# A change to a kernel

A Trainium2 kernel in Tile. Each change is traced through the code before it is run; then its result is given, and at the end why.

## The inputs

From the reference program:

~~~python
D_MODEL = 1024
BATCH = 1
SEQ = 256
DEPTH = 1
CHUNK = 64
EPS = 1e-6
N_BRANCH = 2
CONV_DIM = D_MODEL
CONV_WIDTH = 3
SSM_EXPAND = 2
D_SSM = SSM_EXPAND * D_MODEL
SSM_HEAD_DIM = 64
SSM_HEADS = D_SSM // SSM_HEAD_DIM
SSM_GROUPS = 8
SSM_STATE = 128
SSM_CONV_WIDTH = 4
SSM_CONV_DIM = D_SSM + 2 * SSM_GROUPS * SSM_STATE
DT_MIN = 1e-3
DT_MAX = 1e-1
D_FF = 4 * D_MODEL
N_MOD = 6
HEAD_DIM = 64
FOX_HEADS = 8
DIFF_HEADS = 4
FOX_WIDTH = FOX_HEADS * HEAD_DIM
DIFF_WIDTH = DIFF_HEADS * 2 * HEAD_DIM
MIX_WIDTH = FOX_WIDTH + DIFF_WIDTH
IN_WIDTH = 3 * FOX_WIDTH + FOX_HEADS + 3 * DIFF_WIDTH
D_FF_2 = ((8 * D_MODEL // 3 + 255) // 256) * 256
BLOCK_Q = 128
_drawn_inputs = setup_inputs
def setup_inputs(seed=0):
    out = dict(first_inputs(seed))
    for name, value in second_inputs(seed + 1).items():
        if name != "x":
            out[name + "_2"] = value
    return out
def setup_inputs(seed=0):
    import zlib
    import numpy as np
    out = dict(_drawn_inputs(seed))
    spreads = {}
    factors = {'ssm_conv_b': 8.0,
     'd_skip': 7.037,
     'ssm_norm_w': 3.275,
     'ln1_g_2': 8.0,
     'ln2_g_2': 8.0,
     'b_f_2': 8.0,
     'fox_qk_g_2': 8.0,
     'diff_qk_g_2': 8.0,
     'diff_lam_2': 3.197,
     'diff_norm_g_2': 26.428}
    for name, (base, spread) in spreads.items():
        noise = np.random.default_rng([zlib.crc32(name.encode()), seed]).standard_normal(out[name].shape)
        drawn = base * np.exp(spread * noise) if base else spread * noise
        out[name] = __import__('jax').numpy.asarray(drawn.astype(out[name].dtype))
    for name, factor in factors.items():
        out[name] = (out[name] * factor).astype(out[name].dtype)
    return out
~~~

## The kernel

This version passes the check below. Parts that the changes do not touch are left out, as marked.

~~~python
from contextlib import ExitStack
import concourse.bass as bass
import concourse.tile as tile
from concourse import mybir
from concourse.masks import make_identity
from concourse._compat import with_exitstack
F32 = mybir.dt.float32
F32R = mybir.dt.float32r
AF = mybir.ActivationFunctionType
ALU = mybir.AluOpType
AX = mybir.AxisListType
D = 1024
S = 256
EPS = 1e-6
# ... lines 15 to 20 left out
WH_BUFS = 4
WL_BUFS = 4
# ... lines 23 to 31 left out
def tile_hybrid_blocks(ctx: ExitStack, tc: tile.TileContext, a: dict, out: bass.AP, dbg=None):
    nc = tc.nc
    PSUM = bass.MemoryType.PSUM
    const = ctx.enter_context(tc.tile_pool(name="const", bufs=1))
    raw_p = ctx.enter_context(tc.tile_pool(name="raw", bufs=RAW_BUFS))
    w_p = ctx.enter_context(tc.tile_pool(name="w", bufs=W_BUFS))
# ... lines 38 to 41 left out
    ps_acc = ctx.enter_context(tc.tile_pool(name="psacc", bufs=4, space=PSUM))
    ps_mm = ctx.enter_context(tc.tile_pool(name="psmm", bufs=2, space=PSUM))
# ... lines 44 to 55 left out
    cur = {}
    def phase(name):
        st_ = ExitStack()
        cur["p"] = st_.enter_context(tc.tile_pool(name=name, bufs=1, reuse_waits="tile"))
        return st_
    def lpair(name, dt=F32):
        return cur["p"].tile([128, 2, 256], dt, tag="lp", name=name, bufs=cur["n"])
    def flat(t):
        return t.rearrange("p a b -> p (a b)")
    def split(f, name, mk=None):
        if mk is None:
            h, l, _ = halves(name)
# ... lines 68 to 80 left out
    def do_load():
        i = st["load"]
        ap = units[i][1]
        kk, n = ap.shape[1], ap.shape[2]
# ... lines 85 to 90 left out
    def do_split(part=None):
# ... lines 92 to 96 left out
        if part != 1:
            v = raws.pop(i)
            kk = v.shape[1]
            nn = v.shape[1] * v.shape[2]
            wh = w_p.tile([128, 2048], F32R, tag="wh", name="wh", bufs=WH_BUFS)[:, :nn].rearrange("p (k n) -> p k n", k=kk)
            wl = w_p.tile([128, 2048], F32R, tag="wl", name="wl", bufs=WL_BUFS)[:, :nn].rearrange("p (k n) -> p k n", k=kk)
            for q in range(2):
                sl = slice(q * kk // 2, (q + 1) * kk // 2)
                act(wh[:, sl, :], v[:, sl, :], AF.Copy)
            half_done[i] = (v, wh, wl)
        if part != 0:
            v, wh, wl = half_done.pop(i)
            kk = v.shape[1]
            for q in range(2):
                sl = slice(q * kk // 2, (q + 1) * kk // 2)
                e_ = pool if i < 8 and q == 0 else dve
# ... lines 113 to 128 left out
    def split_by_hand():
        i = st["split"]
        v = raws.pop(i)
        kk, nn = v.shape[1], v.shape[1] * v.shape[2]
        wh = w_p.tile([128, 2048], F32R, tag="wh", name="wh", bufs=WH_BUFS)
        wl = w_p.tile([128, 2048], F32R, tag="wl", name="wl", bufs=WL_BUFS)
# ... lines 135 to 137 left out
        def part(q, eng):
            sl = slice(q * nn // 4, (q + 1) * nn // 4)
# ... lines 140 to 161 left out
        for _, fn in due:
# ... lines 163 to 174 left out
    nhalf = const.tile([128, 8], F32, name="nhalf")
# ... lines 176 to 181 left out
    before = const.tile([128, 128], F32, name="before")
    pool.tensor_scalar(before, tri3[:, 0, :], 1.0, None, op0=ALU.subtract)
    def rstd(ss, n, mul, name):
        ms = const.tile([128, n], F32, tag="ms", name=name + "m", bufs=4)
        rs = const.tile([128, n], F32, tag="rs", name=name + "r", bufs=6)
        dve.tensor_scalar(ms, ss, mul, EPS, op0=ALU.mult, op1=ALU.add)
# ... lines 188 to 200 left out
        ps = aux("adaps")
# ... lines 202 to 205 left out
    def ada_cols_of(blk, sec, rows):
        gate = {1: 0, 2: 2}.get(sec)
# ... lines 208 to 213 left out
        if gate is not None:
            scr = dram_p.tile([2, 512], F32, name=f"gscr{blk}{sec}")
            src = rows.rearrange("(j r) c -> j r c", r=32)[gate : gate + 2, 0, :]
            nc.gpsimd.dma_start(scr, src)
            ada_gate[blk, sec] = scr
    def ada_units(blk, sec):
        w = a["w_ada" if blk == 0 else "w_ada_2"][0]
        def one(k):
            def fn(v):
                if k == 0:
                    ada_acc_start(blk, sec)
                t = acc_tiles[blk, sec]
                for q in range(2):
                    sl = slice(1024 * q, 1024 * q + 1024)
                    dve.scalar_tensor_tensor(t[:, sl], v[:, 0, sl], ada_c[-1][:, 8 * blk + k : 8 * blk + k + 1], t[:, sl],
                                             op0=ALU.mult, op1=ALU.add)
                if k == 7:
                    at(2, lambda: ada_finish(blk, sec))
# ... lines 232 to 243 left out
    for gp in range(4):
        x1_, x2_ = (("gl", 4), ("gl", 5)) if gp == 0 else (("so", 2 * gp - 2), ("so", 2 * gp - 1))
        B_, C_, z0, z1, s0, s1 = ("B", gp), ("C", gp), ("z", 2 * gp), ("z", 2 * gp + 1), ("xs", 2 * gp), ("xs", 2 * gp + 1)
# ... lines 247 to 263 left out
        for _ in range(ada_at.count(idx)):
# ... lines 265 to 281 left out
    for _, c0 in qkv:
# ... lines 283 to 293 left out
    def norm_stats(xt, t, name):
        ss = const.tile([128, 1], F32, tag="ss", name=name + "ss", bufs=4)
        junk = cur["p"].tile([128, D], F32, tag="xn", name="junk", bufs=2)
        act(junk, xt[:, t, :], AF.Square, accum_out=ss)
        return ss
    def to_feature(xn, t, fs, g, sh):
        for kq in range(2):
            ps = aux("tf").rearrange("p (k c) -> p k c", k=4)
            for k in range(4):
                kk = 4 * kq + k
                pe.transpose(ps[:, k, :], xn[:, kk * 128 : (kk + 1) * 128], ident)
            for k in range(4):
                kk = 4 * kq + k
                dst = fs[kk // 2][:, kk % 2, t * 128 : (t + 1) * 128]
# ... lines 308 to 317 left out
    def mod_cols(blk, which, ln):
        if which == 1:
            sh = ada_cols[blk, 0][:, 0:2, :]
            sc = ada_cols[blk, 0][:, 2:4, :]
        else:
            sh = ada_cols[blk, 1][:, 2:4, :]
# ... lines 324 to 327 left out
    NS = 6
# ... lines 329 to 332 left out
    for i, src in enumerate((a["c"][0], a["c_2"][0], a["ln1"][0], a["b_ada"][0, 0:1024], a["b_ada"][0, 1024:2048])):
# ... lines 334 to 346 left out
    r1 = cur["p"].tile([96, 128], F32, tag="r1", name="r1")
# ... lines 348 to 402 left out
    first = [ps_mm.tile([128, 2, 256], F32, tag="mm", name="first") for _ in range(2)]
    first += [ps_acc.tile([128, 2, 256], F32, tag="acc", name="first") for _ in range(NS - 2)]
    gs0 = const.tile([128, 2, 8], F32, name="gs0")
    ac0 = {}
    KP = 5
# ... lines 408 to 417 left out
    def part0(p):
        a0.pop((p, 0))
        v, t = a0.pop((p, 1)), ac0.pop(p)
        ps = aux("adaps")
        for g in range(4):
            l_, r_ = (crep[:, g, :], v[:, KP + g - 4]) if g < 3 else (ones32, t)
# ... lines 424 to 429 left out
        ps = aux("adacs")
# ... lines 431 to 441 left out
        act(f, f, AF.Identity, scale=gs0[:, 1, k : k + 1], bias=gs0[:, 0, k : k + 1])
# ... lines 443 to 446 left out
    def high_w(k):
        v = raws.pop(k)
        wh, wl = (w_p.tile([128, 2048], F32R, tag=n_, name=n_, bufs=4)[:, :1536].rearrange("p (k n) -> p k n", k=3)
                  for n_ in ("wh", "wl"))
        for sl in (slice(1, 3), slice(0, 1)):
            act(wh[:, sl, :], v[:, sl, :], AF.Copy)
        splits[k] = (wh, wl, v)
    def low_w(k):
        wh, wl, v = splits[k]
        for sl in (slice(1, 3), slice(0, 1)):
# ... lines 457 to 460 left out
        for _ in range(n):
            pe.matmul(first[NS - 1].rearrange("p a b -> p (a b)")[:, :256], ident, tri3.rearrange("p a b -> p (a b)")[:, :256],
                      start=True, stop=True)
    def prod0(k, n):
        wh, wl = splits[k]
# ... lines 466 to 473 left out
    uh, ul, _ = zip(*[halves("u") for _ in range(4)])
    n1 = [rstd(norm_stats(x0, t, "n1"), 1, 1.0 / D, "n1") for t in range(2)]
    xns = [scaled(x0, t, n1[t]) for t in range(2)]
    acc0(0, 0)
    acc0(0, 1)
    for t in range(2):
        for kq in range(2):
            ps = aux("tf").rearrange("p (k c) -> p k c", k=4)
            for k in range(4):
                kk = 4 * kq + k
# ... lines 484 to 552 left out
        for dst, src in later_smalls:
# ... lines 554 to 572 left out
    def xk(tiles):
        return lambda k: tiles[k // 2][:, k % 2, :]
    def ws_wide(w, xq, nk, name):
        wh, wl = w
        ps = [ps_mm.tile([128, 2, 256], F32, tag="mm", name=name), aux(name + "j").rearrange("p (i c) -> p i c", i=2)]
# ... lines 578 to 586 left out
    def gather(ps, dst):
        for j in range(2):
            act(dst[:, j, :], ps[j][:, 1, :], AF.Copy)
            dve.tensor_tensor(dst[:, j, :], ps[j][:, 0, :], dst[:, j, :], op=ALU.add)
        return dst
    def ws_unit(w, ps, xh, xl, nk):
        wh, wl = w
        for j in range(2):
            for n, (ww, xx) in enumerate(((wh, xh), (wh, xl), (wl, xh))):
                for k in range(nk):
                    pe.matmul(ps[:, j, :], ww[:, k, j * 128 : (j + 1) * 128], xx(k),
# ... lines 598 to 603 left out
    def small_proj(us, w, name):
        ps = aux(name)
        for k in range(8):
            g = k % 4
            pe.matmul(ps[32 * g : 32 * g + 32, :S], w[:, k, :], xk(us)(k), start=(k < 4), stop=(k >= 4), skip_group_check=True)
        return ps
    def small_sum(part, n, name):
        ps = aux(name)[:, :64].rearrange("p (t n) -> p t n", t=2)
# ... lines 612 to 614 left out
    def tiles(n, name):
        t = flat(cur["p"].tile([128, 2, 256], F32, tag=cur["tmp"], name=name, bufs=cur["n"]))
        return [t[:, 64 * i : 64 * i + 2 * n].rearrange("p (t n) -> p t n", t=2) for i in range(6)]
    def log1p_exp_neg_abs(v, e, d, z, p, q):
        dve.scalar_tensor_tensor(e, v, -1.0, v, op0=ALU.mult, op1=ALU.min)
        act(e, e, AF.Exp)
        dve.tensor_scalar(d, e, 2.0, None, op0=ALU.add)
# ... lines 622 to 627 left out
        for k in (6, 4, 2):
            dve.scalar_tensor_tensor(p, p, LOGC[k], e, op0=ALU.add, op1=ALU.mult)
            dve.scalar_tensor_tensor(q, q, LOGC[k - 1], d if k == 2 else e, op0=ALU.add, op1=ALU.mult)
        dve.scalar_tensor_tensor(p, p, LOGC[0], q, op0=ALU.add, op1=ALU.add)
        dve.tensor_tensor(p, p, z, op=ALU.mult)
    def cums(tok, n, name, ct, scr):
# ... lines 634 to 639 left out
        ch = flat(cur["p"].tile([128, 2, 256], F32, tag=cur["tmp"], name=name + "ch", bufs=cur["n"]))[:n, :S]
        act(ch, pc[:n, 256:512], AF.Copy)
        nc.gpsimd.dma_start(scr, ch)
    def spread(gen, n=1):
        for _ in range(n):
# ... lines 645 to 651 left out
    def do_dt():
        ps = small_proj(us, wdt, "dtps")
# ... lines 654 to 656 left out
        ps = small_sum(part, 32, "dtsum")
        v, e, d, z, p, q = tiles(32, "dt")
        dve.tensor_tensor(v, ps, both(small[:, 0, :]), op=ALU.add)
# ... lines 660 to 662 left out
        dve.scalar_tensor_tensor(dtt, p, 2.0, v, op0=ALU.mult, op1=ALU.add)
# ... lines 664 to 667 left out
    e_p = cur["p"]
    cur["n"] = 17
    cur["tmp"] = "lp"
# ... lines 671 to 677 left out
    def xbc_evac(ps, tile0, dst):
# ... lines 679 to 681 left out
        ps = c
        for j in range(2):
            ti = tile0 + j
            act(v[:, j, :], ps[:, j, :], AF.Identity, scale=cwx[:, 96 + ti : 97 + ti], bias=cbh[:, ti : ti + 1])
        for j in range(2):
            ti = tile0 + j
            for d in range(1, 4):
                wc = cwx[:, 32 * (3 - d) + ti : 32 * (3 - d) + ti + 1]
                dve.scalar_tensor_tensor(v[:, j, d:], ps[:, j, : S - d], wc, v[:, j, d:], op0=ALU.mult, op1=ALU.add)
        th = lpair("th")
        act(th, v, AF.Tanh)
        dve.scalar_tensor_tensor(dst, th, 1.0, v, op0=ALU.add, op1=ALU.mult)
    def ssd1(g):
        bt = b_t[g // 2][:, g % 2, :]
        ct = c_t[g // 2][:, g % 2, :]
        ps = aux("scps")
# ... lines 698 to 706 left out
        for j in range(2):
            e = e_p.tile([128, 2, 384], F32, tag="E", name="E", bufs=4)
            for h in range(2):
                hh = 4 * g + 2 * j + h
                act(e[:, h, 0:256], r[:, 2 * j + h, :], AF.Relu, scale=-1.0, bias=cumt[:, 0, hh : hh + 1])
                act(e[:, h, 256:384], r[:, 2 * j + h, 128:256], AF.Relu, scale=-1.0, bias=cumt[:, 1, hh : hh + 1])
            act(e, e, AF.Exp, scale=-1.0)
            es.append(e)
# ... lines 715 to 724 left out
    def ssd2(g, m, xd):
        ps = aux("yps").rearrange("p (j t) -> p j t", j=2)
# ... lines 727 to 735 left out
        for j in range(2):
            dve.scalar_tensor_tensor(y[:, j, :], x[:, j, :], skc[:, 2 * g + j : 2 * g + j + 1], ps[:, j, :],
                                     op0=ALU.mult, op1=ALU.add)
# ... lines 739 to 741 left out
    def ssd3(g, y2):
        ps = aux("y2t").rearrange("p (t f) -> p t f", t=2)
# ... lines 744 to 746 left out
        ss = const.tile([128, 2], F32, tag="ss2", name="ss2", bufs=2)
        y3 = lpair("y3")
        for t in range(2):
            act(y3[:, t, :], ps[:, t, :], AF.Square, accum_out=ss[:, t : t + 1])
        rs = rstd(ss, 2, 1.0 / (4 * 256), "yn")
        for t in range(2):
            act(y3[:, t, :], ps[:, t, :], AF.Copy, scale=rs[:, t : t + 1])
        at(2, lambda: ssd4(g, y3))
    def ssd4(g, y3):
        ps = aux("y3t").rearrange("p (j t) -> p j t", j=2)
# ... lines 757 to 760 left out
        for j in range(2):
            w = nwh[:, 2 * g + j : 2 * g + j + 1]
            act(h[:, j, :], ps[:, j, :], AF.Copy, scale=w)
            dve.scalar_tensor_tensor(l[:, j, :], ps[:, j, :], w, h[:, j, :].bitcast(F32), op0=ALU.mult, op1=ALU.subtract)
# ... lines 765 to 767 left out
    m_h, m_l = [], []
    gl_p, am_p = [], []
    for idx, (kind, i) in enumerate(plan_a):
# ... lines 771 to 780 left out
        if kind == "so":
            if not ssm_acc:
                ssm_acc = [ps_acc.tile([128, 2, 256], F32, tag="acc", name="ssmacc") for _ in range(4)]
            wh, wl = w
            for q in range(4):
                for j in range(2):
                    for k in range(2):
                        n0 = (2 * q + j) * 128
                        a_h, a_l = wh[:, k, n0 : n0 + 128], wl[:, k, n0 : n0 + 128]
                        xh, xl = yh_t[i][:, k, :], yl_t[i][:, k, :]
                        for n, (l_, r_) in enumerate(((a_h, xh), (a_h, xl), (a_l, xh))):
                            pe.matmul(ssm_acc[q][:, j, :], l_, r_,
                                      start=(i == 0 and j == 0 and k == 0 and n == 0),
                                      stop=(i == 7 and j == 1 and k == 1 and n == 2), skip_group_check=True)
            if i == 7:
                for q in range(4):
                    m = lpair("m")
                    dve.scalar_tensor_tensor(m, gl_t.pop(4 + q), 1.0, ssm_acc[q], op0=ALU.add, op1=ALU.mult)
                    dve.tensor_tensor(m, m, a_t.pop(q), op=ALU.add)
                    h, l = split(m, "m")
                    m_h.append(h)
                    m_l.append(l)
            tick()
            continue
        if idx < 6:
            ps = first[idx]
        elif idx not in (6, 7, 8, 10) and idx < 18:
# ... lines 808 to 812 left out
        elif kind == "co":
            ws_unit(w, ps, xk(yc_h), xk(yc_l), 8)
        else:
            ws_unit(w, ps, xk(uh), xk(ul), 8)
        if kind in ("B", "C", "xs"):
            dst = lpair(kind)
            xbc_evac(ps, {"B": 16, "C": 24, "xs": 0}[kind] + 2 * i, dst)
            {"B": b_t, "C": c_t, "xs": xs_t}[kind][i] = dst
            if kind == "xs" and i in z_t:
                at(1, lambda g=i: ssd1(g))
        elif kind == "z":
            th = lpair("zth")
            act(th, ps, AF.Tanh, scale=0.5)
            zz = lpair("zz")
            dve.scalar_tensor_tensor(zz, th, 1.0, ps, op0=ALU.add, op1=ALU.mult)
# ... lines 828 to 830 left out
        elif kind == "cc":
# ... lines 832 to 834 left out
        elif kind == "cx":
# ... lines 836 to 839 left out
            for j in range(2):
                ti = 2 * i + j
                act(v[:, j, :], pr_[:, j, :], AF.Copy, scale=cw[:, 16 + ti : 17 + ti])
                for d in (1, 2):
                    wc = cw[:, 8 * (2 - d) + ti : 8 * (2 - d) + ti + 1]
                    dve.scalar_tensor_tensor(v[:, j, d:], pr_[:, j, : S - d], wc, v[:, j, d:], op0=ALU.mult, op1=ALU.add)
            cc_t["v"] = v
        elif kind == "cb":
            y = lpair("yc")
            dve.tensor_tensor(y, ps, cc_t.pop("v"), op=ALU.mult)
            yc_h[i], yc_l[i] = split(y, "yc", lpair)
        elif kind == "gl":
            if i >= 2 and i % 2 == 0:
                gl_p[:] = pairs("glth", 2)
            th = gl_p[i % 2] if i >= 2 else lpair("glth")
            act(th, ps, AF.Tanh, scale=0.5)
            gl_t[i] = th
        elif kind == "co":
            if i == 0:
                am_p[:] = pairs("am", 2)
            t = am_p[i] if i < 2 else lpair("am")
            dve.scalar_tensor_tensor(t, gl_t.pop(i), 1.0, ps, op0=ALU.add, op1=ALU.mult)
            a_t[i] = t
# ... lines 863 to 875 stand in the diff
        return [[ps_acc.tile([128, 512], F32, tag="acc", name="tmacc") for _ in range(2)] for _ in range(2)]
    def bphase(name):
        st_ = ExitStack()
        cur["b"] = st_.enter_context(tc.tile_pool(name=name, bufs=1, reuse_waits="tile"))
        return st_
    def gate_rows(blk, sec):
        g = xt_p.tile([128, D], F32, tag="row", name="gate", bufs=2)
        nc.gpsimd.dma_start(g, ada_gate[blk, sec].rearrange("j c -> (j c)").partition_broadcast(128))
        return g
    def tiny(n, name):
        return const.tile([128, n], F32, tag="tiny", name=name, bufs=16)
    def residual(accs, t, gate, x):
        for c in range(2):
            sl = slice(c * 512, (c + 1) * 512)
            tmp = cur["b"].tile([128, 512], F32, tag="rtmp", name="rtmp", bufs=2)
            dve.tensor_tensor(tmp, accs[t][c], gate[:, sl], op=ALU.mult)
            (pool if c == 0 else dve).tensor_tensor(x[:, t, sl], tmp, x[:, t, sl], op=ALU.add)
            yield c, sl
    def square_sum(src, name):
        junk = cur["b"].tile([128, 512], F32, tag="junk", name="junk", bufs=1)
# ... lines 896 to 1028 stand in the diff
        w2, w3 = [get(3), get(3)], []
# ... lines 1030 to 1040 stand in the diff
        for k in range(2 * n):
            pe.transpose(pt[:, k, :], f[:, k * 128 : (k + 1) * 128], ident)
        for i, (h, l) in enumerate(his):
            ts = slice(t * 128, (t + 1) * 128)
            act(h[:, :, ts], pt[:, 2 * i : 2 * i + 2, :], AF.Copy)
            dve.tensor_tensor(l[:, :, ts], pt[:, 2 * i : 2 * i + 2, :], h[:, :, ts].bitcast(F32), op=ALU.subtract)
    xt_p = ctx.enter_context(tc.tile_pool(name="xtok", bufs=1, side="right", reuse_waits="tile"))
    x = xt_p.tile([128, 2, D], F32, name="x")
    nc.sync.dma_start(x, a["x"][0].rearrange("(t p) d -> p t d", p=128))
    bph = bphase("b1")
    gate = gate_rows(0, 1)
    dve.tensor_scalar(gate, gate, 0.5, None, op0=ALU.mult)
    accs = new_acc()
    for i in range(2):
# ... lines 1055 to 1062 stand in the diff
    gate = gate_rows(0, 2)
    fnb = xt_p.tile([128, D], F32, tag="row", name="fnb", bufs=2)
    nc.sync.dma_start(fnb, a["final_norm"].partition_broadcast(128))
    accs = new_acc()
    hid = {}
    def down(i, n):
        h, l = hid.pop(i)
        tm_unit(get(), accs, lambda k: h[:, k, :], lambda k: l[:, k, :], 0, i == 0, i == n - 1)
        tick()
    for i in range(2):
        hid[i] = (lpair("hidh", F32R), lpair("hidl", F32R))
    for t in range(2):
        ps = up_ps[t]
        r, f = flat(lpair("r")), flat(lpair("f"))
        act(r, ps, AF.Relu)
        dve.tensor_tensor(f, r, r, op=ALU.mult)
        to_hid(f, t, [hid[0], hid[1]])
    tick()
    for i in range(2, 16):
        r = gather(ws_wide(get(), u2q, 8, "up"), lpair("r"))
        dve.scalar_tensor_tensor(r, r, 0.0, r, op0=ALU.max, op1=ALU.mult)
        hid[i] = split(r, "hid", lpair)
        tick()
# ... lines 1086 to 1100 stand in the diff
        part = cur["b"].tile([128, 512], F32, tag="junk", name="fgpart", bufs=1)[:, :S]
        act(part, ps[:, :S], AF.Copy)
        return part
    def forget(part):
        ps = small_sum(part, 8, "fgsum")
        v, e, d, z, p, q = (const.tile([128, 2, 8], F32, name=f"fg{i}") for i in range(6))
        dve.tensor_tensor(v, ps, both(bf), op=ALU.add)
        log1p_exp_neg_abs(v, e, d, z, p, q)
        dve.tensor_scalar(v, v, 0.0, None, op0=ALU.min)
        dve.scalar_tensor_tensor(ftok, p, -2.0, v, op0=ALU.mult, op1=ALU.add)
    fs, u3h, u3l, _ = boundary(fns[0], gate, x, 1, 1, col("ln1g2", 8), fns[1], fnb, (forget_part, forget))
    ph.close()
    tick()
    bph.close()
    ada_st.close()
    gate = gate_rows(1, 1)
    ph = phase("attn")
    at_p = cur["p"]
    cur["n"] = 6
    cur["tmp"] = "sm"
# ... lines 1121 to 1128 left out
    dve.tensor_reduce(lsum, lp, axis=AX.X, op=ALU.add)
    act(lsum, lsum, AF.Exp)
    dve.tensor_scalar(lam, lsum[:, 1:2], -1.0, LAM_INIT, op0=ALU.mult, op1=ALU.add)
    dve.tensor_tensor(lam, lam, lsum[:, 0:1], op=ALU.add)
# ... lines 1133 to 1141 left out
    def fox_bias(half):
        rb = nb["rb"]
        for h in range(4 * half, 4 * half + 4):
            dve.scalar_tensor_tensor(nb0[h % 2][:, h // 2, :], rb[:, h, 0:128], fct[:, 0, h : h + 1], fmask[:, 128:256],
                                     op0=ALU.subtract, op1=ALU.subtract)
            dve.scalar_tensor_tensor(rb[:, h, :], rb[:, h, :], fct[:, 1, h : h + 1], fmask,
                                     op0=ALU.subtract, op1=ALU.subtract)
    qkT, vtok = {}, {}
    def norm_qk(nm, ps, t):
        qn = at_p.tile([128, 512], F32, tag="qn", name="qn", bufs=3)
        act(qn, ps, AF.Square)
        ss = const.tile([128, 8], F32, tag="ss8", name="ss8", bufs=2)
        dve.tensor_reduce(ss, qn.rearrange("p (h d) -> p h d", h=8), axis=AX.X, op=ALU.add)
        rs = rstd(ss, 8, 1.0 / 64, "qk")
        dve.tensor_tensor(qn.rearrange("p (h d) -> p h d", h=8), ps.rearrange("p (h d) -> p h d", h=8),
                          rs.unsqueeze(2).to_broadcast([128, 8, 64]), op=ALU.mult)
        gi = {"fq": 0, "fk": 1, "dq": 2, "dk": 3}[nm]
        dst = qkT[nm]
        def tr():
# ... lines 1161 to 1163 left out
            act(dst[:, :, t * 128 : (t + 1) * 128], pt, AF.Copy, scale=gq[:, gi : gi + 1])
        at({"dq": 2, "dk": 2, "fq": 1, "fk": 2}[nm], tr)
    mx_h, mx_l = {}, {}
    def soft(q, k, p0, n, qt, bias):
        w = 128 if qt == 0 else 256
        pss = [aux("lg").rearrange("p (n w) -> p n w", w=w) for _ in range(2)]
        for i in range(n):
            for e in range(2):
                sl = slice(64 * e, 64 * e + 64)
                pe.matmul(pss[e][:, i, :], q[sl, p0 + i, qt * 128 : (qt + 1) * 128], k[sl, p0 + i, 0:w], start=True, stop=True)
        res = []
        for e in range(2):
            s = at_p.tile([128, 512], F32, tag="sm", name="sm", bufs=6).rearrange("p (n w) -> p n w", w=w)
            dve.scalar_tensor_tensor(s, pss[e], 0.125, bias(e), op0=ALU.mult, op1=ALU.subtract)
# ... lines 1178 to 1180 left out
            for i in range(n):
                act(s[:, i, :], s[:, i, :], AF.Exp, bias=mx[:, i : i + 1], accum_out=sm[:, i : i + 1])
            r = const.tile([128, n], F32, tag="rsum", name="rsum", bufs=10)
            dve.reciprocal(r, sm)
            res.append((s, r))
        return res
# ... lines 1187 to 1195 left out
    def fox_soft(key, p0, n, qt):
        bias = (lambda e: nb0[e]) if qt == 0 else (lambda e: nb["rb"][:, 2 * p0 + e : 2 * (p0 + n) : 2, :])
        sr = soft(qkT["fq"], qkT["fk"], p0, n, qt, bias)
        for s_, r_ in sr:
            dve.tensor_tensor(s_, s_, r_.unsqueeze(2).to_broadcast(list(s_.shape)), op=ALU.mult)
        fsm[key] = [s_ for s_, _ in sr]
    def fox_av(hp):
        v, s0, s1 = vtok["fv"], fsm[0], fsm[1 + hp]
        mx_h[hp], mx_l[hp], _ = halves("mx")
        for i in range(2):
            p = 2 * hp + i
            o = ps_mm.tile([128, 512], F32, tag="mm", name="fo")
            pts = [transposed(s0[e][:, p, :], s1[e][:, i, :], "fpt") for e in range(2)]
# ... lines 1209 to 1216 left out
            hh, ll = mx_h[hp][:, i, :], mx_l[hp][:, i, :]
            act(hh, o[:, :256], AF.Copy)
            dve.tensor_tensor(ll, o[:, :256], hh.bitcast(F32), op=ALU.subtract)
    dout = {}
    dmap = {}
    def diff_bias():
# ... lines 1223 to 1225 left out
        for h in range(4):
            dve.scalar_tensor_tensor(dbias[:, h, :], dist, 2.0 ** (-8.0 * (h + 1) / 4), fmask, op0=ALU.mult, op1=ALU.subtract)
        dmap["bias"] = dbias
    def maps(h0, n, qt):
        w = 128 if qt == 0 else 256
        (s1, r1_), (s2, r2_) = soft(qkT["dq"], qkT["dk"], h0, n, qt, lambda e: dmap["bias"][:, h0 : h0 + n, 256 - w :])
        dve.tensor_scalar(r2_, r2_, lam, None, op0=ALU.mult)
        for i in range(n):
            dve.tensor_scalar(s2[:, i, :], s2[:, i, :], r2_[:, i : i + 1], None, op0=ALU.mult)
            dve.scalar_tensor_tensor(s1[:, i, :], s1[:, i, :], r1_[:, i : i + 1], s2[:, i, :],
                                     op0=ALU.mult, op1=ALU.subtract)
        dmap[qt, h0] = s1
    def diff_av(t, hp):
# ... lines 1239 to 1241 left out
        for i in range(2):
# ... lines 1243 to 1247 left out
            ts = at_p.tile([128, 384], F32, tag="pts", name="dpts", bufs=3)
            act(ts[:, : 128 * (t + 1)], pt[:, : 128 * (t + 1)], AF.Copy)
            for k in range(t + 1):
                pe.matmul(dout[t][:, h, :], ts[:, k * 128 : (k + 1) * 128], v[k][:, 128 * h : 128 * h + 128],
                          start=(k == 0), stop=(k == t))
    def diff_out(t):
        if t == 0:
            for hp in range(2):
                mx_h[2 + hp], mx_l[2 + hp], _ = halves("mx")
        o = dout[t]
        ss = const.tile([128, 4], F32, tag="ss4", name="ss4", bufs=2)
        on = at_p.tile([128, 4, 128], F32, tag="qn", name="on", bufs=3)
        for h in range(4):
            act(on[:, h, :], o[:, h, :], AF.Square, accum_out=ss[:, h : h + 1])
        rs = rstd(ss, 4, 1.0 / 128, "dn")
        dve.tensor_tensor(on, o, rs.unsqueeze(2).to_broadcast([128, 4, 128]), op=ALU.mult)
# ... lines 1264 to 1266 left out
        for hp in range(2):
            hh = mx_h[2 + hp][:, :, t * 128 : (t + 1) * 128]
            ll = mx_l[2 + hp][:, :, t * 128 : (t + 1) * 128]
            act(hh, pt[:, 2 * hp : 2 * hp + 2, :], AF.Copy, scale=dng)
            dve.scalar_tensor_tensor(ll, pt[:, 2 * hp : 2 * hp + 2, :], dng, hh.bitcast(F32), op0=ALU.mult, op1=ALU.subtract)
    T = {}
    for i, (nm, v_) in enumerate((
            ("bias", 2), ("cum", 3),
            ("m0", 5), ("m1", 6), ("m2", 7),
# ... lines 1276 to 1278 left out
            ("s0", 11), ("s1", 11))):
        T[nm] = v_
    at(T["bias"], diff_bias)
    at(T["cum"], lambda: cums(ftok, 8, "fcum", fct, fscr))
    at(T["m0"], lambda: maps(0, 4, 0))
    at(T["m1"], lambda: maps(0, 2, 1))
    at(T["m2"], lambda: maps(2, 2, 1))
    at(T["a00"], lambda: diff_av(0, 0))
    at(T["a01"], lambda: diff_av(0, 1))
    at(T["o0"], lambda: diff_out(0))
    at(T["a10"], lambda: diff_av(1, 0))
    at(T["rb"], load_rb)
    at(T["a11"], lambda: diff_av(1, 1))
    at(T["nb0"], lambda: fox_bias(0))
    at(T["nb1"], lambda: fox_bias(1))
    at(T["o1"], lambda: diff_out(1))
    at(T["s0"], lambda: fox_soft(0, 0, 4, 0))
    at(T["s1"], lambda: fox_soft(1, 0, 2, 1))
    QB = 25
    for qi, (nm, _) in enumerate(qkv):
        if qi == 0:
            ps = dq_ps
        else:
            ps = [(ps_mm.tile([128, 512], F32, tag="mm", name=nm) if QB >> qi & 1 else
                   ps_acc.tile([128, 512], F32, tag="acc", name=nm)) for _ in range(2)]
# ... lines 1304 to 1310 stand in the diff
            v = [flat(t) for t in pairs(nm, 2)] if nm == "fv" else [
                at_p.tile([128, 512], F32, tag="dv", name=nm, bufs=2) for _ in range(2)]
            for t in range(2):
                act(v[t], ps[t], AF.Copy)
            vtok[nm] = v
        else:
            qkT[nm] = at_p.tile([128, 4, S], F32, tag=nm, name=nm)
            for t in range(2):
                norm_qk(nm, ps[t], t)
        tick()
    accs = new_acc()
    tm_unit(get(), accs, xk(mx_h), xk(mx_l), 4, True, False)
    tick()
    fox_soft(2, 2, 2, 1)
    fox_av(0)
    tm_unit(get(), accs, xk(mx_h), xk(mx_l), 6, False, False)
    tick()
    drain()
    fox_av(1)
# ... lines 1330 to 1337 stand in the diff
    ph = phase("mlp2")
    cur["n"] = 14
    accs = new_acc()
    hid[0] = (lpair("hidh", F32R), lpair("hidl", F32R))
    for t in range(2):
        ps = gu_ps[t]
        tmp = flat(lpair("gu"))
        act(tmp[:, 0:256], ps[:, 0:256], AF.Tanh, scale=0.5)
        dve.scalar_tensor_tensor(tmp[:, 0:256], tmp[:, 0:256], 1.0, ps[:, 0:256], op0=ALU.add, op1=ALU.mult)
        dve.tensor_tensor(tmp[:, 256:512], ps[:, 256:512], tmp[:, 0:256], op=ALU.mult)
        to_hid(tmp[:, 256:512], t, [hid[0]])
    tick()
    for i in range(1, 11):
        w = get()
        v = gather(ws_wide(w, u4q, 8, "gate"), lpair("gv"))
        th = lpair("gth")
        act(th, v, AF.Tanh, scale=0.5)
        sg = lpair("sg")
        dve.scalar_tensor_tensor(sg, th, 1.0, v, op0=ALU.add, op1=ALU.mult)
        tick()
        w = get()
        f = gather(ws_wide(w, u4q, 8, "up2"), lpair("hid"))
        dve.tensor_tensor(f, f, sg, op=ALU.mult)
        hid[i] = split(f, "hid", lpair)
# ... lines 1362 to 1365 left out
    for t in range(2):
        for c, sl in residual(accs, t, gate, x):
            nc.sync.dma_start(out[0, t * 128 : (t + 1) * 128, sl], x[:, t, sl])
# ... lines 1369 to 1374 left out
def kernel(**inputs):
# ... lines 1376 to 1387 left out
    for i, (shape, dtype) in enumerate(_OUTS):
        dt = _mybir.dt.from_np(_np.dtype(dtype))
        outs.append(nc.dram_tensor(f"out_{i}_dram", shape, dt, kind="ExternalOutput").ap())
# ... lines 1391 to 1394 left out
~~~

## The check

Each version is built for the chip and then run in the instruction-level simulator with its race detector on. The run must end, and the outputs must be finite and agree with the reference within bounds. A version can fail by a data race, a semaphore race, a deadlock, NaN or inf, wrong values, a read of memory that it has not written, or a refusal by the build. The simulator fills memory that was never written with NaN and refuses most reads of bytes that still belong to an earlier tile. Tile gives a tile its slot at its first write; tiles of one tag take their slots in the order in which the code first writes them, while other ready work may be reordered; a deadlock over slots is found when the kernel is built.

## Change 1, to the kernel above

~~~diff
--- before.py
+++ after.py
@@ -863,13 +863,13 @@
         tick()
     drain()
     ph.close()
-    def tm_unit(w, accs, xh, xl, k0, first, last, ts=(0, 1)):
+    def tm_unit(w, accs, xh, xl, k0, first, last, ts=(0, 1), cs=(0, 1)):
         wh, wl = w
         for t in ts:
             for kk in range(2):
                 lh, ll = xh(k0 + kk)[:, t * 128 : (t + 1) * 128], xl(k0 + kk)[:, t * 128 : (t + 1) * 128]
                 for n, (l_, ww) in enumerate(((lh, wh), (lh, wl), (ll, wh))):
-                    for c in range(2):
+                    for c in cs:
                         pe.matmul(accs[t][c], l_, ww[:, kk, c * 512 : (c + 1) * 512],
                                   start=(first and kk == 0 and n == 0), stop=(last and kk == 1 and n == 2))
     def new_acc():
@@ -896,133 +896,156 @@
         ss = tiny(1, name)
         act(junk, src, AF.Square, accum_out=ss)
         return ss
-    def mean_eps(ss, name):
-        m0, m1 = tiny(1, name + "0"), tiny(1, name + "1")
-        dve.tensor_scalar(m0, ss[0], 1.0 / D, EPS, op0=ALU.mult, op1=ALU.add)
-        dve.tensor_scalar(m1, ss[1], 1.0 / D, m0, op0=ALU.mult, op1=ALU.add)
-        return m1
     def boundary(last, gate, x, blk, which, ln, first, fnb=None, extra=None):
         g, sh = mod_cols(blk, which, ln)
         fs = pairs("f", 4)
         hs, ls, hl = zip(*[halves("fs") for _ in range(4)])
-        srcs, xns, s1, s2, ms, rss = [None, None], [None, None], [[], []], [[], []], [None, None], [None, None]
-        def res(t, c):
+        srcs, xns, s1, s2, rss, r1s = ([None, None] for _ in range(6))
+        tmps = {}
+        def res(t, c, step):
             sl = slice(c * 512, (c + 1) * 512)
             e_ = pool if c == 0 and t == 1 else dve
-            if c == 0:
-                srcs[t] = x[:, t, :] if fnb is None else cur["b"].tile([128, D], F32, tag="xq", name="xq", bufs=2)
-            tmp = cur["b"].tile([128, 512], F32, tag="rtmp", name="rtmp", bufs=2)
-            dve.tensor_tensor(tmp, accs[t][c], gate[:, sl], op=ALU.mult)
-            e_.tensor_tensor(x[:, t, sl], tmp, x[:, t, sl], op=ALU.add)
-            if fnb is not None:
+            if step == 0:
+                if c == 0:
+                    srcs[t] = x[:, t, :] if fnb is None else cur["b"].tile([128, D], F32, tag="xq", name="xq", bufs=2)
+                    s1[t], s2[t] = tiny(2, "s1"), tiny(2, "s2")
+                tmps[t, c] = cur["b"].tile([128, 512], F32, tag="rtmp", name="rtmp", bufs=2)
+                dve.tensor_tensor(tmps[t, c], accs[t][c], gate[:, sl], op=ALU.mult)
+            elif step == 1:
+                e_.tensor_tensor(x[:, t, sl], tmps[t, c], x[:, t, sl], op=ALU.add)
+            elif fnb is not None:
                 e_.tensor_tensor(srcs[t][:, sl], x[:, t, sl], fnb[:, sl], op=ALU.mult)
         def sq(t, c):
             sl = slice(c * 512, (c + 1) * 512)
-            s1[t].append(square_sum(x[:, t, sl], "s1"))
-            if fnb is not None:
-                s2[t].append(square_sum(srcs[t][:, sl], "s2"))
-        def stat(t):
-            m = mean_eps(s1[t], "m")
-            ms[t] = m
-            if fnb is not None:
-                e0, e1, m = tiny(1, "e0"), tiny(1, "e1"), tiny(1, "me")
-                dve.tensor_scalar(e0, ms[t], EPS, None, op0=ALU.mult)
-                dve.tensor_scalar(e1, s2[t][0], 1.0 / D, e0, op0=ALU.mult, op1=ALU.add)
-                dve.tensor_scalar(m, s2[t][1], 1.0 / D, e1, op0=ALU.mult, op1=ALU.add)
-            rss[t] = tiny(1, "rs")
-            pool.tensor_tensor(rss[t], m, nhalf[:, :1], op=ALU.pow)
+            for v, s in ((x[:, t, :], s1), (srcs[t], s2))[: 1 if fnb is None else 2]:
+                junk = cur["b"].tile([128, 512], F32, tag="junk", name="junk", bufs=1)
+                act(junk, v[:, sl], AF.Square, accum_out=s[t][:, c : c + 1])
+        def stat(t, c):
+            a, b = s1[t][:, c : c + 1], s2[t][:, c : c + 1]
+            if c == 0:
+                rss[t] = tiny(3, "rs")
+                r1s[t] = tiny(2, "r1")
+                dve.tensor_scalar(r1s[t][:, 0:1], a, D * EPS, None, op0=ALU.add)
+                if fnb is not None:
+                    dve.tensor_scalar(rss[t][:, 0:1], a, EPS, D * EPS * EPS, op0=ALU.mult, op1=ALU.add)
+                    dve.tensor_tensor(rss[t][:, 0:1], rss[t][:, 0:1], b, op=ALU.add)
+            else:
+                if fnb is None:
+                    dve.tensor_tensor(rss[t][:, 1:2], a, r1s[t][:, 0:1], op=ALU.add)
+                else:
+                    dve.scalar_tensor_tensor(rss[t][:, 0:1], a, EPS, rss[t][:, 0:1], op0=ALU.mult, op1=ALU.add)
+                    dve.tensor_tensor(rss[t][:, 1:2], b, rss[t][:, 0:1], op=ALU.add)
+                pool.tensor_tensor(rss[t][:, 2:3], rss[t][:, 1:2], nhalf[:, :1], op=ALU.pow)
         def norm(t, kq):
             if kq == 0:
                 xns[t] = cur["b"].tile([128, D], F32, tag="xn", name="xn", bufs=2)
             sl = slice(kq * 512, (kq + 1) * 512)
-            dve.tensor_scalar(xns[t][:, sl], srcs[t][:, sl], rss[t], None, op0=ALU.mult)
+            dve.tensor_scalar(xns[t][:, sl], srcs[t][:, sl], rss[t][:, 2:3], D ** 0.5, op0=ALU.mult, op1=ALU.mult)
         def tf(t, kq):
             ps = aux("tf").rearrange("p (k c) -> p k c", k=4)
             for k in range(4):
                 pe.transpose(ps[:, k, :], xns[t][:, (4 * kq + k) * 128 : (4 * kq + k + 1) * 128], ident)
             return ps
-        def mod(t, p, ps):
-            for j in (1, 0):
-                kk = 2 * p + j
-                dst = fs[p][:, j, t * 128 : (t + 1) * 128]
-                if j:
-                    act(dst, ps[:, kk % 4, :], AF.Identity, scale=g[:, kk : kk + 1], bias=sh[:, kk : kk + 1])
-                else:
-                    dve.tensor_scalar(dst, ps[:, kk % 4, :], g[:, kk : kk + 1], sh[:, kk : kk + 1], op0=ALU.mult, op1=ALU.add)
+        def mod(t, kk, ps, eng, dst=None):
+            dst = (fs if dst is None else dst)[kk // 2][:, kk % 2, t * 128 : (t + 1) * 128]
+            src = ps[kk // 4][:, kk % 4, :]
+            if eng is dve:
+                dve.tensor_scalar(dst, src, g[:, kk : kk + 1], sh[:, kk : kk + 1], op0=ALU.mult, op1=ALU.add)
+            else:
+                act(dst, src, AF.Identity, scale=g[:, kk : kk + 1], bias=sh[:, kk : kk + 1])
         def high(t, p):
             ts = slice(t * 128, (t + 1) * 128)
             act(hs[p][:, :, ts], fs[p][:, :, ts], AF.Copy)
-        def low(t, p):
+        def low(t, *ps_):
             ts = slice(t * 128, (t + 1) * 128)
-            dve.tensor_tensor(ls[p][:, :, ts], fs[p][:, :, ts], hs[p][:, :, ts].bitcast(F32), op=ALU.subtract)
-        def feature(t, ps, between):
-            for p in range(4):
-                mod(t, p, ps[p // 2])
-                if p > 0:
+            for p in ps_:
+                dve.tensor_tensor(ls[p][:, :, ts], fs[p][:, :, ts], hs[p][:, :, ts].bitcast(F32), op=ALU.subtract)
+        def mods(t, ps):
+            for j in range(2):
+                mod(t, j, ps, act, hs)
+                mod(t, j, ps, dve)
+            for p in (1, 2, 3):
+                mod(t, 2 * p + 1, ps, act)
+                mod(t, 2 * p, ps, dve)
+                if p > 1:
                     high(t, p - 1)
-                if p > 1:
-                    low(t, p - 2)
-                    between(p - 2)
             high(t, 3)
-            low(t, 2)
-            low(t, 3)
         def final(t):
             if fnb is not None:
-                r1 = tiny(1, "r1")
-                pool.tensor_tensor(r1, ms[t], nhalf[:, :1], op=ALU.pow)
-                dve.tensor_scalar(x[:, t, :], srcs[t], r1, None, op0=ALU.mult)
+                a, r = s1[t][:, 1:2], r1s[t]
+                pool.tensor_tensor(r[:, 0:1], a, r[:, 0:1], op=ALU.add)
+                pool.tensor_tensor(r[:, 1:2], r[:, 0:1], nhalf[:, :1], op=ALU.pow)
+                dve.tensor_scalar(x[:, t, :], srcs[t], r[:, 1:2], D ** 0.5, op0=ALU.mult, op1=ALU.mult)
         u = (hs, ls)
-        def mid(i):
-            if i == 1:
-                res(1, 1)
-            if i == 1:
-                sq(1, 0)
         with tc.manual_schedule():
-            last(0, 0)
-            last(0, 1)
-            res(0, 0)
-            res(0, 1)
+            last(0, 0, 0)
+            last(0, 1, 0)
+            for step in range(3):
+                res(0, 0, step)
             sq(0, 0)
+            stat(0, 0)
+            last(0, 0, 1)
+            last(0, 1, 1)
+            for step in range(3):
+                res(0, 1, step)
             sq(0, 1)
-            stat(0)
-            last(1, 0)
-            last(1, 1)
+            stat(0, 1)
+            last(1, 0, 0)
+            last(1, 1, 0)
+            last(1, 0, 1)
+            res(1, 0, 0)
             norm(0, 0)
             norm(0, 1)
-            res(1, 0)
+            for step in (1, 2):
+                res(1, 0, step)
             ps = [tf(0, kq) for kq in range(2)]
-            feature(0, ps, mid)
+            last(1, 1, 1)
+            mods(0, ps)
+            first(0, 0, False, u)
+            first(0, 1, False, u)
+            sq(1, 0)
+            stat(1, 0)
+            for step in range(3):
+                res(1, 1, step)
             sq(1, 1)
-            stat(1)
-            final(0)
-            first(0, 0, u)
+            low(0, 0, 1)
+            stat(1, 1)
+            first(0, 0, True, u)
+            low(0, 2)
             norm(1, 0)
             norm(1, 1)
-            n0 = 2 if fnb is not None else 0
-            first(0, 1, u, 0, n0)
+            low(0, 3)
             ps = [tf(1, kq) for kq in range(2)]
-            first(0, 1, u, n0, 8)
-            feature(1, ps, lambda i: None)
+            first(0, 1, True, u)
+            mods(1, ps)
+            first(1, 0, False, u)
+            first(1, 1, False, u)
             f2 = split_by_hand()
+            low(1, 0, 1)
             for q in range(4):
                 f2(q, None)
+                if q == 0:
+                    low(1, 2, 3)
                 f2(q, dve)
+            final(0)
             final(1)
             if blk == 0:
                 ccol2 = const.tile([128, 16], F32, name="ccol2")
                 dve.tensor_copy(ccol2, ccol)
                 ada_c.append(ccol2)
-            first(1, 0, u)
+            first(1, 0, True, u)
             more = extra[0](fs) if extra else None
-            first(1, 1, u)
+            first(1, 1, True, u)
             if extra:
                 extra[1](more)
         return fs, hs, ls, hl
-    def tm_first(w, i, ps, u, t, k0, k1):
+    def passes(low, lh, ll, wh, wl):
+        return ((2, ll, wh),) if low else ((0, lh, wh), (1, lh, wl))
+    def tm_first(w, i, ps, u, t, low):
         wh, wl = w
-        for k in range(k0, k1):
+        for k in range(8):
             lh, ll = (xk(v)(k)[:, t * 128 : (t + 1) * 128] for v in u)
-            for n, (l_, ww) in enumerate(((lh, wh), (lh, wl), (ll, wh))):
+            for n, l_, ww in passes(low, lh, ll, wh, wl):
                 pe.matmul(ps[:, i * 256 : (i + 1) * 256], l_, ww[:, k, :], start=(i == 0 and k == 0 and n == 0),
                           stop=(i == 1 and k == 7 and n == 2), skip_group_check=True)
     def around(last, first):
@@ -1030,11 +1053,11 @@
         skip_ada()
         ahead(2)
         drain()
-        def fn(t, i, u, k0=0, k1=8):
+        def fn(t, i, low, u):
             if len(w3) <= i:
                 w3.append(take())
-            first(w3[i], t, i, u, k0, k1)
-        return (lambda t, i: last(w2[i], t, i)), fn
+            first(w3[i], t, i, u, low)
+        return (lambda t, i, c: last(w2[i], t, i, c)), fn
     def to_hid(f, t, his):
         n = len(his)
         pt = aux("hidt").rearrange("p (k c) -> p k c", k=4)
@@ -1055,8 +1078,8 @@
         tm_unit(get(), accs, xk(m_h), xk(m_l), 2 * i, i == 0, False)
         tick()
     up_ps = [ps_mm.tile([128, 512], F32, tag="mm", name="up0") for _ in range(2)]
-    fns = around(lambda w, t, i: tm_unit(w, accs, xk(m_h), xk(m_l), 4 + 2 * i, False, i == 1, (t,)),
-                 lambda w, t, i, u, k0, k1: tm_first(w, i, up_ps[t], u, t, k0, k1))
+    fns = around(lambda w, t, i, c: tm_unit(w, accs, xk(m_h), xk(m_l), 4 + 2 * i, False, i == 1, (t,), (c,)),
+                 lambda w, t, i, u, low: tm_first(w, i, up_ps[t], u, t, low))
     _, u2h, u2l, u2q = boundary(fns[0], gate, x, 0, 2, col("ln2", 8), fns[1])
     ph = phase("mlp1")
     cur["n"] = 9
@@ -1086,15 +1109,16 @@
         down(i - 2, 16)
     cur.pop("raw", None)
     dq_ps = [ps_mm.tile([128, 512], F32, tag="mm", name="dq") for _ in range(2)]
-    def qkv_half(ps, w, kb, t, u, k0=0, k1=4):
+    def qkv_half(ps, w, kb, t, u, *lows):
         wh, wl = w
-        for k in range(k0, min(k1, 4)):
-            kk = 4 * kb + k
-            lh, ll = (xk(v)(kk)[:, t * 128 : (t + 1) * 128] for v in u)
-            for n, (l_, ww) in enumerate(((lh, wh), (lh, wl), (ll, wh))):
-                pe.matmul(ps[t], l_, ww[:, k, :], start=(kk == 0 and n == 0), stop=(kk == 7 and n == 2))
-    fns = around(lambda w, t, i: tm_unit(w, accs, xk([hid[14 + i][0]]), xk([hid[14 + i][1]]), 0, False, i == 1, (t,)),
-                 lambda w, t, i, u, k0, k1: qkv_half(dq_ps, w, i, t, u, k0, k1))
+        for low in lows:
+            for k in range(4):
+                kk = 4 * kb + k
+                lh, ll = (xk(v)(kk)[:, t * 128 : (t + 1) * 128] for v in u)
+                for n, l_, ww in passes(low, lh, ll, wh, wl):
+                    pe.matmul(ps[t], l_, ww[:, k, :], start=(kk == 0 and n == 0), stop=(kk == 7 and n == 2))
+    fns = around(lambda w, t, i, c: tm_unit(w, accs, xk([hid[14 + i][0]]), xk([hid[14 + i][1]]), 0, False, i == 1, (t,), (c,)),
+                 lambda w, t, i, u, low: qkv_half(dq_ps, w, i, t, u, low))
     ftok = const.tile([128, 2, 8], F32, name="ftok")
     def forget_part(fs):
         ps = small_proj(fs, wfg, "fgps")
@@ -1304,7 +1328,7 @@
             for kb in range(2):
                 w = get()
                 for t in range(2):
-                    qkv_half(ps, w, kb, t, (u3h, u3l))
+                    qkv_half(ps, w, kb, t, (u3h, u3l), False, True)
                 if kb == 0:
                     tick()
         if nm in ("fv", "dv"):
@@ -1330,8 +1354,8 @@
     ph.close()
     bph = bphase("b3")
     gu_ps = [ps_mm.tile([128, 512], F32, tag="mm", name="gu0") for _ in range(2)]
-    fns = around(lambda w, t, i: tm_unit(w, accs, xk(mx_h), xk(mx_l), 2 * i, False, i == 1, (t,)),
-                 lambda w, t, i, u, k0, k1: tm_first(w, i, gu_ps[t], u, t, k0, k1))
+    fns = around(lambda w, t, i, c: tm_unit(w, accs, xk(mx_h), xk(mx_l), 2 * i, False, i == 1, (t,), (c,)),
+                 lambda w, t, i, u, low: tm_first(w, i, gu_ps[t], u, t, low))
     _, u4h, u4l, u4q = boundary(fns[0], gate, x, 1, 2, col("ln2g2", 8), fns[1])
     gate = gate_rows(1, 2)
     dve.tensor_scalar(gate, gate, 0.5, None, op0=ALU.mult)
~~~

### Trace

1. The hunks in order.
- `tm_unit` gains `cs`, restricting which `accs[t][c]` banks a call feeds.
- `boundary` drops `mean_eps`. Sums of squares go to columns of `tiny(2)` tiles, and `rss`/`r1s` hold sums and roots. `res` gains a step, `mod` gains an engine and a destination, and `low` takes several indices. The schedule issues high passes before low passes.
- `passes`, `tm_first` and `around`'s `fn` take `low` instead of `k0, k1`.
- The up-projection lambdas (`up_ps`) follow the new signature.
- `qkv_half` takes `*lows`, and its `dq_ps` lambdas change.
- The loop in the attention phase calls `qkv_half(..., False, True)`.
- The `gu_ps` lambdas follow the new signature.

2. Does splitting `tm_unit` by column break an accumulation group? `new_acc` makes four [128, 512] F32 tiles of 2048 bytes, one bank each. For t=0, c=0 the calls are `last(0, 0, 0)` and `last(0, 1, 0)`. Both pass first=False, and `i == 1` gives the stop. For c=1 the two calls follow with the same flags on another bank. `res(0, 0, 0)` reads `accs[0][0]` after both weight units for that bank. In total t in {0,1}, i in {0,1}, c in {0,1} gives eight calls, and all eight appear: for t=1 they are (0,0), (1,0), (0,1), (1,1) in (i,c). `res(1, 1, 0)` comes after `last(1, 1, 1)`. Closed by `for c in cs`.

3. Is the new statistic the same number? The old one was sum/D + EPS. The new one is (sum + D*EPS)^-0.5 times `D ** 0.5`, which is equal. With `fnb`, D times the old `me` is s2 + EPS*s1 + D*EPS*EPS. The c=0 trip forms EPS*a + D*EPS*EPS + b in column 0. The c=1 trip adds EPS*a to column 0, writes column 1 with b added, and takes the power into column 2. `norm` reads `rss[t][:, 2:3]`. `final` adds column 1 of `s1` to `r1s[t][:, 0:1]`, which the c=0 trip wrote in both cases. The algebra holds.

4. Are there unwritten statistics when `fnb is None`? `s2[t]` is made but never written, and `b` is only a slice there. The `None` branch at c=1 uses `a` and `r1s` alone. The loop in `sq` is cut to one entry by `[: 1 if fnb is None else 2]`. No read of `s2` exists in that case. The `tiny` tag sees four tiles per t, eight per boundary, against `bufs=16`. No slot pressure arises here.

5. Are the high parts complete before the high passes? In `mods(0, ps)`, j=0 and j=1 write `hs[0]` by ScalarE and `fs[0]` by VectorE. p=1 writes `fs[1]` columns 3 and 2. p=2 writes `fs[2]`, then `high(t, 1)`. p=3 writes `fs[3]`, then `high(t, 2)`, and last comes `high(t, 3)`. All four `hs` tiles are filled for t before `first(0, 0, False, u)`. `low` subtracts the stored `hs[0]` from `fs[0]`, so any small difference between the two engines' affine results is carried in `ls[0]`. Both engines read the same transpose bank. The Trainium skill's PSUM page makes simultaneous access by two engines to one bank and quadrant an error, and semaphores that Tile generates keep a same-bank pair apart. The values close.

6. Do start and stop survive in `tm_first`? For t=0 the order is i=0 high, i=1 high, i=0 low, i=1 low. The start falls on i=0, k=0, n=0 only. By the PSUM page's rule, that clears the bits of the whole bank, so the first i=1 matmul overwrites columns 256:512 and later ones add. The stop falls on i=1, k=7, n=2, the last matmul. For `qkv_half`, start is kk=0, n=0 and stop is kk=7, n=2, and the low pass of i=1 comes last. Both closed.

7. Are the low parts complete before the low passes? `passes(True, ...)` yields `((2, ll, wh),)`, so a low pass reads `ls`. The schedule for t=0 is:
`low(0, 0, 1)`
`stat(1, 1)`
`first(0, 0, True, u)`
`low(0, 2)`
`norm(1, 0)`, `norm(1, 1)`
`low(0, 3)`.
`low(t, *ps_)` with (0, 0, 1) has t=0 and ps_=(0, 1), so only `ls[0]` and `ls[1]`, columns 0:128, are written at that point.

8. Which indices does `first(0, 0, True, u)` read? For the qkv case, `kk = 4 * kb + k` with kb=0 gives kk 0..3, and `xk` maps these to `tiles[k // 2]`, namely `ls[0]` and `ls[1]`. Both are written, and i=1 needs `ls[2]` and `ls[3]`, written before `first(0, 1, True, u)`. The qkv boundary is sound.

9. For `tm_first`, i selects output columns: `ps[:, i * 256 : (i + 1) * 256]`. The contraction is `for k in range(8)` in every call. By hand with t=0, i=0, low=True:
- k=0: `ls[0][:, 0, 0:128]`, written.
- k=3: `ls[1][:, 1, 0:128]`, written.
- k=4: `ls[2][:, 0, 0:128]`, whose only writer is `low(0, 2)`, issued afterwards.
- k=7: `ls[3][:, 1, 0:128]`, whose writer is `low(0, 3)`, later still.
The matmul at k=4 therefore takes as `lhsT` bytes that nothing has written under this name.

10. Could another writer cover them? `halves("fs")` is called at the start of `boundary`, so these are fresh tiles. `mods` writes only `hs` and `fs`, and t=1's `low` calls come later and cover columns 128:256. Could scheduling rescue the order? Dependencies follow the order in which the code writes the accesses, so `low(0, 2)` becomes a write after the read and must wait for the matmul. The block is also under `tc.manual_schedule()`. The read always precedes the write.

11. Which boundary meets it first? `boundary(fns[0], gate, x, 0, 2, ...)` is the first call, and its `fns` come from `around(..., lambda w, t, i, u, low: tm_first(...))`. So the first boundary hits it, before the qkv one. The `gu_ps` boundary would hit it again. The body of `halves` is left out, so whether `l` shares one allocation with `h` is not visible. Either way the `ls[2]` bytes are unwritten or an earlier tile's.

12. Remaining places. For t=1, `low(1, 0, 1)` and `low(1, 2, 3)` both precede `first(1, 0, True, u)`, so all four are present. `split_by_hand` comes after `last(1, 1, 1)`, so slots of the two `w2` units can be released while both `w3` units stay live within four. The later call `qkv_half(ps, w, kb, t, (u3h, u3l), False, True)` uses finished tiles.

13. Weighing: one fault, present on every schedule. The low pass of the first up-projection half for t=0 reads `ls[2]` and `ls[3]` ahead of `low(0, 2)` and `low(0, 3)`. The access is ordered, so it is not a race. NaN or wrong sums in `up_ps` would only follow from it. The forecast is a read of unwritten memory, or of an earlier tile's bytes, in the first boundary.

Verdict before the run: it reads memory that it has not written, or goes out of bounds (chance of passing: 3 in 100).

### Result

The version read memory that it had not written, or went out of bounds.

~~~text
RuntimeError: Attempt to read data for sbuf tensor fs_4820 (id: 532) accessed memory that's potentially conflicting with
  - m_4695 (line 47, id: 506)
~~~

## Trying a fix

Steps 7 to 9 already found this fault. The message's `fs_4820` (id 532) fits the `halves("fs")` allocation, read before `low(0, 2)` and `low(0, 3)` wrote its tiles; `m_4695` (id 506) is the earlier tile whose bytes lie there. The low pass must follow both writes.

~~~diff
--- before.py
+++ after.py
@@ -1011,9 +1011,9 @@
             low(0, 0, 1)
             stat(1, 1)
-            first(0, 0, True, u)
             low(0, 2)
             norm(1, 0)
             norm(1, 1)
             low(0, 3)
+            first(0, 0, True, u)
             ps = [tf(1, kq) for kq in range(2)]
             first(0, 1, True, u)
~~~

All four `ls` tiles hold columns 0:128 before any low pass of t=0, in all three boundaries. No engine's own order changes: VectorE keeps its sequence, and TensorE still has this pass before `tf(1, kq)`. Both `w3` units are already taken, so slot demand does not grow. The t=1 passes already follow their `low` calls. The remaining risk is a fault in a later boundary that this stop hid, perhaps in left-out lines such as `aux` or `halves`. Chance of passing: 88 in 100.

The patched version passed the check.

The run confirms that moving the call below `low(0, 3)` cures the fault, and no later boundary failed the check; the patched version was not run on a chip. For `qkv_half` the move was not needed, since its `kb` 0 pass reads only `ls[0]` and `ls[1]`.

## Why change 1 failed

The rule comes from the code: a low pass may be issued only after the columns it reads of every low tile are written. In `tm_first`, `i` selects output columns and each half walks all eight k, so it needs four tiles; `qkv_half` needs two for `kb` 0. Before the change, `feature(0, ps, mid)` issued all four `low` calls ahead of `first(0, 0, u)`. A chip would be harmed too: by the code, the matmul would multiply stale bytes into `up_ps` (not run).

The trace in hindsight. The forecast was right. Step 9 decided it, by running `range(8)` by hand against the two tiles that step 7 found written; step 8 showed why the same schedule suits `qkv_half`. Step 10 rested in part on unseen behaviour of `manual_schedule`, step 11 left open how `halves` allocates, and step 12's slot remark rested on left-out lines. The message shows that the bytes still belonged to an earlier tile, one of the two possibilities that step 11 named. The patched version keeps the split columns, statistics and start and stop flags of steps 2 to 6, so they pass in the simulator.

To carry over. When one schedule with split high and low passes serves several callbacks, expand each callback's contraction range and check that the part it reads of every low tile is written before that call; a half may mean half the contraction in one and half the output columns in another.
